# A change to a kernel

A Trainium2 kernel in raw Bass. Each change is traced through the code before it is run; then its result is given, and at the end why.

## The inputs

From the reference program:

~~~python
D_MODEL = 1024
BATCH = 1
SEQ = 512
DEPTH = 2
HEAD_DIM = 64
N_EVEN = (DEPTH + 1) // 2
N_ODD = DEPTH // 2
NORM_EPS = 1e-6
D_FF = ((8 * D_MODEL // 3 + 255) // 256) * 256
POOL_WINDOWS = (2, 4, 8, 16)
POOL_GROUPS = len(POOL_WINDOWS)
POOL_WIDTH = D_MODEL // 4
POOL_GC = POOL_WIDTH // POOL_GROUPS
ATTN_Q_HEADS = (3 * D_MODEL // 4) // HEAD_DIM
ATTN_KV_HEADS = ATTN_Q_HEADS // 3
GQA_GROUP = ATTN_Q_HEADS // ATTN_KV_HEADS
WINDOW = 128
ATTN_BLOCK = 128
ROPE_THETA = 10000.0
EVEN_IN = POOL_WIDTH + (ATTN_Q_HEADS + 2 * ATTN_KV_HEADS) * HEAD_DIM
EVEN_MIX = POOL_WIDTH + ATTN_Q_HEADS * HEAD_DIM
CONV_CH = D_MODEL // 2
CONV_K = 31
SSM_INNER = D_MODEL
SSM_HEAD_DIM = 64
SSM_HEADS = SSM_INNER // SSM_HEAD_DIM
SSM_GROUPS = 4
SSM_STATE = 128
SSM_CONV = 4
SSM_CHUNK = 128
SSM_XBC = SSM_INNER + 2 * SSM_GROUPS * SSM_STATE
ODD_IN = 2 * CONV_CH + SSM_INNER + SSM_XBC + 2 * SSM_HEADS
ODD_MIX = CONV_CH + SSM_INNER
GRID_W = 64
Q_BLOCK = 128
EPS = 1e-6
def setup_inputs(seed=0):
    out = dict(first_inputs(seed))
    for name, value in second_inputs(seed + 1).items():
        if name != "x":
            out[name + "_2"] = value
    return out
def setup_inputs(seed=0):
    import zlib
    import numpy as np
    out = dict(_drawn_inputs(seed))
    spreads = {}
    factors = {'ev_sink': 8.0,
     'cv_ln_b': 4.383,
     'ssm_conv_b': 2.782,
     'q_norm_g_2': 7.412,
     'k_norm_g_2': 7.501,
     'q_a_norm_g_2': 5.779}
    for name, (base, spread) in spreads.items():
        noise = np.random.default_rng([zlib.crc32(name.encode()), seed]).standard_normal(out[name].shape)
        drawn = base * np.exp(spread * noise) if base else spread * noise
        out[name] = jnp.asarray(drawn.astype(out[name].dtype))
    for name, factor in factors.items():
        out[name] = (out[name] * factor).astype(out[name].dtype)
    return out
~~~

## The kernel

This version passes the check below. Parts that the changes do not touch are left out, as marked.

~~~python
from contextlib import ExitStack
import concourse.bass as bass
import numpy as np
from concourse import mybir
P = 128
S = 512
D = 1024
KD = D // P
F = 2816
NF = F // P
EPS = 1e-6
RING = 6
# ... lines 13 to 23 left out
ACCS = 5
STAT, SPREAD = 5, 6
TURNED, HEADS = 5, (4, 7)
BEHIND = 3
F2 = 4096
NH = F2 // 2 // P
HD = 64
# ... lines 31 to 43 left out
QR, KR = 3, 2
# ... lines 45 to 53 left out
        self.tiles = 0
# ... lines 55 to 60 left out
        self.units = 0
# ... lines 62 to 64 left out
    def at(self, name):
        return self.marks.get(name, 0)
    def copy(self):
        k = Counts()
        k.blocks, k.tiles, k.hidden, k.sums, k.squares = self.blocks, self.tiles, self.hidden, self.sums, self.squares
        k.norms, k.xr, k.xn, k.units, k.heads = self.norms, self.xr, self.xn, self.units, self.heads
# ... lines 71 to 77 left out
        self.eng, self.sem, self.n = eng, sem, 0
# ... lines 79 to 84 left out
def build(nc, t, stop=99):
    with ExitStack() as ctx:
        def sb(name, shape, dt=F32):
            return ctx.enter_context(nc.sbuf_tensor(name, shape, dt))
        def sem(name):
            return ctx.enter_context(nc.semaphore(name))
# ... lines 91 to 139 left out
        b_tab, b_small, c_hi, c_lo, b_qk, b_va, b_rot, _, b_qn, b_qr, b_kn, b_kr, b_vb = over(
            "hh", *tab2, *head2, *mid2, ("b_qn", [P, 4, S], F32), ("b_qr", [P, 2, S], F32), ("b_kn", [P, 4, S], F32),
            ("b_kr", [P, S], F32), ("b_vb", [P, 4, S], F32))
# ... lines 143 to 152 left out
        bank = [ctx.enter_context(nc.psum_tensor(f"bank{i}", [P, S], F32)) for i in range(8)]
# ... lines 154 to 157 left out
        blocks_done, acc_drained = sem("blocks_done"), sem("acc_drained")
# ... lines 159 to 170 left out
        side_done, raw_copied, rotated = sem("side_done"), sem("raw_copied"), sem("rotated")
# ... lines 172 to 183 left out
        centered, normed, g_silu, g_rounded, g_split = (sem(n) for n in ("centered", "normed", "g_silu", "g_rounded", "g_split"))
        cb_summed, mean_ready, norm_copied = sem("cb_summed"), sem("mean_ready"), sem("norm_copied")
        turns_done, x_turned = sem("turns_done"), sem("x_turned")
        conv_squared, y_summed, y_rounded, y_split = (sem(n) for n in ("conv_squared", "y_summed", "y_rounded", "y_split"))
        xbc_drained, xbc_begun, g_made = sem("xbc_drained"), sem("xbc_begun"), sem("g_made")
# ... lines 189 to 194 stand in the diff
        def block_done(g):
            return g + 1
        def acc_free(n):
            return n + 1
        def drained(n):
            return ACCS + n + 1
        widths = []
        rounded = [0]
        def half(h):
            return slice(h * HALF, (h + 1) * HALF)
        def load(sp, g, src):
            if g >= RING:
                sp.wait_ge(blocks_done, block_done(g - RING))
# ... lines 208 to 214 left out
        def round_ahead(act, g):
            round_to(act, g + AHEAD + 1)
        def rest_block(pool, g):
            slot, width = g % RING, widths[g]
            pool.wait_ge(w_rounded, g + 1)
            for at in range(0, width, PIECE):
                part = slice(at, min(at + PIECE, width))
# ... lines 222 to 226 left out
        def three(pe, out, slot, k, hi, lo, first, last):
            wh, wl = w_hi[:, slot, k * P:(k + 1) * P], w_lo[:, slot, k * P:(k + 1) * P]
            pe.matmul(out, wh, hi, start=first, stop=False)
            pe.matmul(out, wh, lo, start=False, stop=False)
            return pe.matmul(out, wl, hi, start=False, stop=last)
        def products(pe, out, slot, hi, lo, first, last):
            for k in range(len(hi)):
                mm = three(pe, out, slot, k, hi[k], lo[k], first and k == 0, last and k == len(hi) - 1)
            mm.then_inc(blocks_done, 1)
        def sum_squares(pe, src, first, mean=0, to=STAT):
            for n in range(4):
                mm = pe.matmul(bank[to][:, n:n + 1], src[:, n * P:(n + 1) * P], meancol[:, mean:mean + 1],
                               start=first and n == 0, stop=True, skip_group_check=True)
# ... lines 240 to 252 left out
        def post_sums_pe(pe, e, h):
            pe.wait_ge(sum_used, 2 + e.sums)
            pe.wait_ge(y_squared, e.at("ysq") - 1 + h)
            for n in (2 * h, 2 * h + 1):
                tok = slice(n * P, (n + 1) * P)
                pe.matmul(bank[STAT][:, n:n + 1], sqsum[:, tok], meancol[:, 0:1], start=n == 0, stop=False,
                          skip_group_check=True)
                mm = pe.matmul(bank[STAT][:, n:n + 1], sq[:, 1, tok], meancol[:, 0:1], start=False, stop=True,
# ... lines 261 to 279 left out
        def tail_pe(pe, k, e, parts):
            T, g = k.tiles, k.blocks
            for h in range(2):
                pe.wait_ge(acc_drained, acc_free(T + h))
                n = 0
                for b, (hi, lo) in enumerate(parts):
# ... lines 286 to 295 left out
                    if h == 1:
                        mm.then_inc(blocks_done, 1)
# ... lines 298 to 301 left out
        def tail_square_act(act, c, e, h, y=None):
            if y is not None:
                act.wait_ge(acc_drained, drained(e.tiles - 2 + h))
                src = y[:, KD - 1, half(h)]
            else:
                act.wait_ge(*((half_done, e.at("half")) if h == 0 else (blocks_done, block_done(e.blocks - 1))))
                src = bank[(e.tiles - 2 + h) % ACCS][:, 0:HALF]
            act.activation(sq[:, 1, half(h)], src, ACT.Square).then_inc(y_squared, 1)
        def tail_copy_dve(dve, e, h, y, added):
            src = bank[(e.tiles - 2 + h) % ACCS][:, 0:HALF]
            if added:
                dve.wait_ge(*((half_done, e.at("half")) if h == 0 else (blocks_done, block_done(e.blocks - 1))))
# ... lines 314 to 317 left out
        def grow_dve(dve, ch, e, gain, y, added, short, low):
# ... lines 319 to 331 left out
            for i in range(2 * KD):
# ... lines 333 to 338 left out
                if i == (5 if short else 6):
                    post_rstd_dve(dve, e, 1)
                    dve.wait_ge(acc_drained, drained(e.tiles - 1))
# ... lines 342 to 345 left out
        def last_dve(dve, e, gain, y, added):
# ... lines 347 to 357 left out
            for i in range(2 * KD):
# ... lines 359 to 367 left out
                if i == 6:
                    post_rstd_dve(dve, e, 1)
                    dve.wait_ge(acc_drained, drained(e.tiles - 1))
# ... lines 371 to 403 left out
        def pre_act(act, e, gain, first, y=None, short=False):
            c, L = e.copy(), e.blocks
# ... lines 406 to 432 left out
        def pre_pe(pe, e, first, opened):
            B, T = e.blocks, e.tiles
# ... lines 435 to 437 left out
            for j in range(opened):
                pe.wait_ge(acc_drained, acc_free(T + j))
# ... lines 440 to 447 left out
            def low(i, tiles):
                h, k = divmod(i, KD)
                pe.wait_ge(xl_ready, c.xn + i + 1)
                for j in tiles:
                    out, slot = bank[(T + j) % ACCS][:, half(h)], (B + j) % RING
                    mm = pe.matmul(out, w_hi[:, slot, k * P:(k + 1) * P], xl[:, k, half(h)], start=False, stop=k == KD - 1)
                    if i == 2 * KD - 1:
                        mm.then_inc(blocks_done, 1)
# ... lines 456 to 474 left out
            for j in range(opened, FIRST):
                pe.wait_ge(acc_drained, acc_free(T + j))
# ... lines 477 to 484 left out
                mm.then_inc(blocks_done, 1)
# ... lines 486 to 497 left out
        def squares_pool(pool, ch, src, which, ready, done=None):
# ... lines 499 to 531 left out
        def y_act(act, c, m, y):
            act.wait_ge(sum_used, c.sums + m + 1)
            act.wait_ge(acc_drained, drained(c.tiles + m))
# ... lines 535 to 540 left out
        def y_dve(dve, c, m, blk):
            dve.wait_ge(blocks_done, block_done(blk))
# ... lines 543 to 560 left out
        def ffn_pe(pe, c, e):
            B, T = c.blocks, c.tiles
            for j in range(FIRST, 2 * NF):
                pe.wait_ge(acc_drained, acc_free(T + j))
# ... lines 565 to 569 left out
            for m in range(KD - 1):
                pe.wait_ge(acc_drained, acc_free(k.tiles))
                for b, nk in enumerate(DOWN):
                    if m == 0:
                        pe.wait_ge(hl_done, 2 + c.hidden + 8 * b + nk)
                    products(pe, bank[k.tiles % ACCS][:], take_block(pe, k), *down[b], b == 0, b == 2)
                k.tiles += 1
            tail_pe(pe, k, e, down)
        def ffn_act(act, c, e):
            B, T, H = c.blocks, c.tiles, c.hidden
            for n in range(NF):
                for j in (2 * n, 2 * n + 1):
                    round_ahead(act, B + j)
                act.wait_ge(acc_drained, drained(T + 2 * n))
# ... lines 584 to 589 left out
        def ffn_dve(dve, ch, c):
            B, T, H = c.blocks, c.tiles, c.hidden
            for n in range(NF):
                dve.wait_ge(blocks_done, block_done(B + 2 * n))
# ... lines 594 to 596 left out
                dve.wait_ge(blocks_done, block_done(B + 2 * n + 1))
# ... lines 598 to 600 left out
                dve.wait_ge(acc_drained, drained(T + 2 * n + 1))
# ... lines 602 to 613 left out
        def stream_sp(sp, g, arr, n, at=None, then=None):
# ... lines 615 to 621 left out
        def xs_of(hi, lo, n, first=0):
            return [hi[:, first + k, :] for k in range(n)], [lo[:, first + k, :] for k in range(n)]
        def take_block(pe, c):
            g = c.blocks
            pe.wait_ge(w_rest, g + 1)
            c.blocks += 1
            return g % RING
        def project(pe, c, tile, parts):
            pe.wait_ge(acc_drained, acc_free(tile))
            for b, (hi, lo) in enumerate(parts):
                products(pe, bank[tile % ACCS][:], take_block(pe, c), hi, lo, b == 0, b == len(parts) - 1)
        def y_begin(dve, ch):
            ch.link(dve.memset(sqsum[:], 0.0))
        def out_pe(pe, c, e, parts, first=0):
            for m in range(first, KD - 1):
# ... lines 637 to 646 left out
            tail_act(act, c, g0 + nblk * KD - 1, nblk)
        def out_dve(dve, ch, c, nblk, g0, y, first=0):
            if first == 0:
                y_begin(dve, ch)
            for m in range(first, KD - 1):
# ... lines 652 to 663 stand in the diff
                        idle_pe(pe, bank[HEADS[1]], 10)
                    if g >= 2:
                        pe.wait_ge(probs_ready, g - 1)
                    for side in range(2):
                        mm = pe.matmul(scores[g % 2][:, side, 0:u["keys"]], u["q"][side], u["k"][side],
                                       start=u["opens"], stop=u["closes"], skip_group_check=True)
                    for side in range(2):
                        for at, mask in u["masks"]:
# ... lines 672 to 675 left out
                if 0 <= s - BEHIND < n:
                    u, g = units[s - BEHIND], c.units + s - BEHIND
# ... lines 678 to 692 left out
                            mm.then_inc(scores_ready, 1)
                if 0 <= s - BEHIND - 1 < n:
                    u, g = units[s - BEHIND - 1], c.units + s - BEHIND - 1
                    pe.wait_ge(copied_a, g + 1)
                    pe.wait_ge(copied_b, g + 1)
# ... lines 698 to 703 stand in the diff
                            mm = pe.matmul(bank[HEADS[hd % 2]][side * HD:(side + 1) * HD, u["n"] * P:(u["n"] + 1) * P],
# ... lines 705 to 713 stand in the diff
                    dve.wait_ge(scores_ready, g + 1)
                    if g >= 4:
                        dve.wait_ge(probs_scaled, g - 3)
                    ch.link(dve.reduce_max(r[:, 0:2], scores[g % 2][:, :, 0:u["keys"]], mybir.AxisListType.X))
                    if u["nsink"] is not None:
                        ch.link(dve.scalar_tensor_tensor(out=r[:, 2:4], in0=r[:, 0:2], scalar=-u["scale"], in1=u["nsink"],
                                                         op0=ALU.mult, op1=ALU.min))
                        dve.tensor_tensor(r[:, 6:8], r[:, 2:4], u["nsink"], ALU.subtract).then_inc(rowmax_ready, 1)
                    elif u["col"] is not None:
                        dve.tensor_tensor(r[:, 2:4], r[:, 0:2], stat[:, 1, 8 + u["col"]:10 + u["col"]], ALU.mult)\
                           .then_inc(rowmax_ready, 1)
                    else:
                        dve.tensor_scalar(r[:, 2:4], r[:, 0:2], -u["scale"], None, ALU.mult).then_inc(rowmax_ready, 1)
                if 0 <= s - 1 < n:
                    u, g = units[s - 1], c.units + s - 1
                    r = red[:, g % 4, :]
                    dve.wait_ge(probs_ready, g + 1)
                    if u["nsink"] is not None:
                        ch.link(dve.tensor_tensor(r[:, 4:6], r[:, 4:6], r[:, 6:8], ALU.add))
                    dve.reciprocal(r[:, 8:10], r[:, 4:6]).then_inc(sums_inverted, 1)
                if 0 <= s - BEHIND < n:
                    u, g = units[s - BEHIND], c.units + s - BEHIND
                    dve.wait_ge(turned_b, g + 1)
                    if g >= 2:
                        dve.wait_ge(attended, g - 1)
                    dve.tensor_copy(turned[g % 2][:, 1, 0:u["keys"]], bank[TURNED + 1][:, 0:u["keys"]]).then_inc(copied_b, 1)
                e = s - BEHIND - 2
                if 0 <= e < n and units[e]["n"] == 3:
                    u, hd = units[e], c.heads + units[e]["head"]
                    dve.wait_ge(head_rounded, hd + 1)
                    dve.tensor_tensor(u["lo"], bank[HEADS[hd % 2]][:], u["hi"].bitcast(F32), ALU.subtract)\
                       .then_inc(head_split, 1)
        def attend_act(act, c, units, turned):
            n = len(units)
            for s in range(n + BEHIND + 2):
                if 0 <= s - BEHIND < n:
                    u, g = units[s - BEHIND], c.units + s - BEHIND
# ... lines 751 to 753 left out
                    act.activation(turned[g % 2][:, 0, 0:u["keys"]], bank[TURNED][:, 0:u["keys"]], ACT.Copy)\
# ... lines 755 to 769 left out
                e = s - BEHIND - 1
                if 0 <= e < n and units[e]["n"] == 3:
                    u, g, hd = units[e], c.units + e, c.heads + units[e]["head"]
                    act.wait_ge(attended, g + 1)
                    act.activation(u["hi"], bank[HEADS[hd % 2]][:], ACT.Copy).then_inc(head_rounded, 1)
# ... lines 775 to 785 left out
        def even_units():
            units = []
            for j, pair in enumerate(EVEN_PAIRS):
                keys = pair[0] // 3 // 2
                for n in range(NB):
                    lo, hi = max(n - 1, 0), min(n + 1, NB - 1)
                    halves = (slice(0, HD), slice(HD, P))
# ... lines 793 to 803 left out
        def even_sp(sp, c):
            def tables():
                if c.blocks:
                    sp.wait_ge(blocks_done, block_done(c.blocks - 1))
# ... lines 808 to 810 left out
            stream_sp(sp, c.blocks, t["ev_in"], 12, RING - 1, tables)
            stream_sp(sp, c.blocks + 12, t["ev_out"], 8)
        def even_end(c):
# ... lines 814 to 817 left out
            c.add("rotated", 8)
            attend_end(c, even_units())
            out_end(c)
        def even_pe(pe, c, e):
            k = Counts()
            k.blocks = c.blocks + FIRST
            for n, (kind, i) in list(enumerate(EVEN_ORDER))[FIRST:]:
# ... lines 825 to 828 left out
                elif kind == "turn":
                    pe.wait_ge(acc_drained, acc_free(tile))
                    pe.wait_ge(acc_drained, drained(c.tiles + EVEN_ORDER.index(("val", i))))
# ... lines 832 to 834 left out
                elif kind == "rot":
                    pe.wait_ge(acc_drained, acc_free(tile))
# ... lines 837 to 839 left out
                else:
                    pe.wait_ge(acc_drained, acc_free(tile))
# ... lines 842 to 844 left out
            pe.wait_ge(acc_drained, drained(c.tiles + len(EVEN_ORDER) - 1))
            pe.wait_ge(rotated, 8)
            units = even_units()
            B, T = c.blocks + 12, c.tiles + len(EVEN_ORDER)
            def columns_of(ks):
                for q in ks:
                    for m in range(OPEN):
                        mm = three(pe, bank[(T + m) % ACCS][:], (B + m) % RING, q, m_hi[:, q, :], m_lo[:, q, :],
                                   q == 0, q == KD - 1)
                        if q == KD - 1:
                            mm.then_inc(blocks_done, 1)
# ... lines 856 to 867 left out
        def even_act(act, c):
            g = c.blocks
            for n, (kind, i) in enumerate(EVEN_ORDER):
# ... lines 871 to 874 left out
                if kind == "lin" and i >= 2:
                    act.wait_ge(blocks_done, block_done(g - 1))
                    act.activation(raw[:, i % 4, :], bank[(c.tiles + n) % ACCS][:], ACT.Copy).then_inc(raw_copied, 1)
                if kind == "grp":
                    act.wait_ge(acc_drained, drained(c.tiles + n))
# ... lines 880 to 884 left out
        def even_dve(dve, ch, c):
# ... lines 886 to 891 left out
            def tables():
# ... lines 893 to 895 left out
            def pools(i):
                dve.wait_ge(acc_drained, drained(c.tiles + 1))
# ... lines 898 to 908 left out
            for n, (kind, i) in enumerate(EVEN_ORDER):
                src = bank[(c.tiles + n) % ACCS][:]
                if kind == "lin" and i < 2:
                    dve.wait_ge(blocks_done, block_done(c.blocks + i))
# ... lines 913 to 922 left out
                elif kind == "rot":
                    side += 1
                    dve.wait_ge(side_done, side)
                    if i >= 4:
                        dve.wait_ge(rotated, i - 3)
                    dve.tensor_tensor(tmp[:, i % 2, :], src, e_tab[:, S:2 * S], ALU.mult).then_inc(acc_drained, 1)
                    dve.wait_ge(acc_drained, drained(c.tiles + n))
                    dve.tensor_tensor(e_qk[:, i - 2, :], e_qk[:, i - 2, :], tmp[:, i % 2, :], ALU.add)\
                       .then_inc(rotated, 1)
                elif kind == "grp":
                    side += 1
                    dve.wait_ge(side_done, side)
                    dve.wait_ge(rotated, sum(k == "rot" for k, _ in EVEN_ORDER[:n]))
# ... lines 936 to 944 left out
                else:
                    dve.wait_ge(blocks_done, block_done(c.blocks + 10 + i))
# ... lines 947 to 949 left out
            dve.wait_ge(acc_drained, drained(c.tiles + len(EVEN_ORDER) - 1))
            dve.wait_ge(rotated, 8)
# ... lines 952 to 968 left out
        def odd_sp(sp, c):
            def tables():
                sp.wait_ge(blocks_done, block_done(c.blocks - 1))
# ... lines 972 to 978 left out
        def odd_pool(pool, c):
# ... lines 980 to 1008 left out
            pool.wait_ge(acc_drained, drained(c.tiles + len(ORDER_ODD) - 1))
# ... lines 1010 to 1051 left out
        def odd_pe(pe, c, e):
# ... lines 1053 to 1055 left out
            for at, (kind, n) in enumerate(ORDER_ODD):
# ... lines 1057 to 1062 left out
                pe.wait_ge(acc_drained, acc_free(tile))
# ... lines 1064 to 1071 left out
                for q in range(4):
                    tok = slice(q * P, (q + 1) * P)
# ... lines 1074 to 1080 left out
            pe.wait_ge(acc_drained, drained(T - 2))
# ... lines 1082 to 1091 left out
            def scan(p, half):
                head, st = units[2 * p]
                out, wide = bank[outs[head // 2 % 2]], S - st * P
                if half == 0:
# ... lines 1096 to 1098 left out
                    if p == 1:
                        pe.wait_ge(acc_drained, drained(T - 1))
# ... lines 1101 to 1147 left out
            B = c.blocks + ODD_LINS
            first = [bank[(T + m) % ACCS][:] for m in range(2)]
# ... lines 1150 to 1167 left out
            for m in range(2):
# ... lines 1169 to 1171 left out
                mm.then_inc(blocks_done, 2)
            (gh, gl), (yh, yl) = xs_of(g_hi, g_lo, CONV_T), xs_of(xh, xl, KD)
            hi, lo = gh + yh, gl + yl
            pe.wait_ge(acc_drained, acc_free(T + 2))
# ... lines 1176 to 1181 left out
            mm.then_inc(blocks_done, 2)
            k.blocks, k.tiles = B + 6, T + 3
            out_pe(pe, k, e, [(hi[0:8], lo[0:8]), (hi[8:], lo[8:])], 3)
        def odd_act(act, c):
            act.wait_ge(odd_loaded, 32)
            act.activation(o_a[:, 0:1], o_small[0:32, ALOG:ALOG + 1], ACT.Exp).then_inc(a_ready, 1)
            B, T = c.blocks, c.tiles
# ... lines 1189 to 1193 left out
            for at, (kind, n) in enumerate(ORDER_ODD):
# ... lines 1195 to 1213 left out
                if n < 2 * CONV_T and n % 2 == 1:
                    i = n // 2
                    act.wait_ge(acc_drained, drained(T + n))
# ... lines 1217 to 1222 left out
                elif n > 2 * CONV_T + 16:
# ... lines 1224 to 1226 left out
                    act.wait_ge(acc_drained, drained(T + at))
# ... lines 1228 to 1268 left out
            act.wait_ge(acc_drained, drained(T + len(ORDER_ODD) - 1))
# ... lines 1270 to 1282 left out
        def odd_dve(dve, ch, c):
            B, T = c.blocks, c.tiles
# ... lines 1285 to 1307 left out
            for at, (kind, n) in enumerate(ORDER_ODD):
# ... lines 1309 to 1313 left out
                if kind == "ta":
                    dve.wait_ge(side_done, side + 1)
                    dve.tensor_copy(o_at, src[:, 0:P]).then_inc(acc_drained, 1)
                    dve.wait_ge(acc_drained, drained(T + at))
                    dve.scalar_tensor_tensor(out=o_bt, in0=o_at, scalar=-1.0, in1=o_at, op0=ALU.mult, op1=ALU.min).then_inc(dt_arg, 1)
                    continue
                if kind == "tb":
# ... lines 1321 to 1323 left out
                    dve.wait_ge(acc_drained, drained(T + at))
# ... lines 1325 to 1340 left out
                dve.wait_ge(blocks_done, block_done(B + n))
# ... lines 1342 to 1378 left out
                elif n == 2 * CONV_T + 16:
# ... lines 1380 to 1382 left out
                    dve.wait_ge(acc_drained, drained(T + at))
# ... lines 1384 to 1412 left out
            for s in range(1, n + LAG + 2, 2):
# ... lines 1414 to 1419 left out
                if s < n:
# ... lines 1421 to 1425 left out
                    for part, cols in ((slice(0, wide), slice(st * P, S)), (slice(wide, 640), slice(0, (st + 1) * P))):
# ... lines 1427 to 1455 left out
            dve.wait_ge(blocks_done, block_done(B + LAST + 3))
# ... lines 1457 to 1464 left out
        LINS2 = NORMS2 + [("kr", 0), ("va", 0)]
        CQ, KV, GK, GQ = 0, 1, 2, 3
        ORDER2 = NORMS2[:5] + [("add", CQ), ("add", KV), ("qk", 4), ("qk", 0), ("sum", CQ), ("sum", KV)]
        ORDER2 += [("sum", GK), ("qk", 1), ("spread", RAWS), ("spread", RAWS + 1), ("rot", 0)]
# ... lines 1469 to 1475 stand in the diff
        ROTS2 = [item for item in ORDER2 if item[0] in ("rot", "rotkr", "rotup")]
        SIDES2 = 3 + 1
        UP_TILES = (2, 2, 2)
        def mix2_blocks():
            return [1024] * len(LINS2) + [n * QR * P for n in UP_TILES] + [1024, 1024] + [1024] * (3 * KD) + [1024] * KD
        def grouped_units():
            halves = (slice(0, HD), slice(HD, P))
            return [dict(q=[b_qk[half, j, n * P:(n + 1) * P] for half in halves], k=[b_qk[half, 4, :] for half in halves],
                         opens=True, closes=True, joint=None, head=j,
                         keys=S, col=8 * j + 2 * n, n=n, nsink=None, masks=[],
                         v=[[b_va[:, m * P + half.start:m * P + half.stop] for m in range(4)] for half in halves],
                         hi=ya_hi[:, j, :], lo=ya_lo[:, j, :])
                    for j in range(4) for n in range(4)]
        def latent_units():
            halves = (slice(0, HD), slice(HD, P))
            rows = [slice(32 * i, 32 * i + 32) for i in range(4)]
            return [dict(q=[b_qn[half, j, n * P:(n + 1) * P] for half in halves], k=[b_kn[half, j, :] for half in halves],
                         opens=j % 2 == 0, closes=j % 2 == 1, head=4 + j,
                         joint=[(b_qr[r, j // 2, n * P:(n + 1) * P], b_kr[r, :]) for r in rows] if j % 2 == 0 else None,
                         keys=S, scale=QK ** -0.5, col=None, n=n, nsink=None, masks=[],
                         v=[[b_vb[:, j, m * P + side * HD:m * P + (side + 1) * HD] for m in range(4)] for side in range(2)],
                         hi=yb_hi[:, j, :], lo=yb_lo[:, j, :])
                    for first in (0, 2) for n in range(4) for j in (first, first + 1)]
        mix2_turned = [tmp, b_turned]
        def mix2_sp(sp, c, i):
            def tables():
                sp.wait_ge(blocks_done, block_done(c.blocks - 1))
# ... lines 1503 to 1505 left out
            stream_sp(sp, g, t["b_in"][i], len(LINS2), RING - 1, tables)
            g += len(LINS2)
# ... lines 1508 to 1514 left out
        def mix2_end(c):
            c.blocks += len(mix2_blocks())
            c.tiles += len(TILES2)
            c.add("side", SIDES2 + len(ROTS2))
            c.add("rotated", len(ROTS2))
# ... lines 1520 to 1524 left out
            attend_end(c, grouped_units())
            attend_end(c, latent_units())
            c.tiles += 4 * KD
            c.add("tables", 1)
            out_end(c)
        def stat_cols(i):
            return slice(8 * i, 8 * i + 8) if i < RAWS else slice(8 * RAWS + 4 * (i - RAWS), 8 * RAWS + 4 * (i - RAWS) + 4)
# ... lines 1532 to 1534 left out
        ROOTS2 = {GK: slice(32, 48), GQ + 3: slice(0, 32)}
        def rotated_tile(kind, i):
            if kind == "rotkr":
                return b_kr[:], ("kr", 0)
            if kind == "rotup":
                return b_qr[:, i, :], ("upr", i)
            return b_qk[:, i, :], ("qk", i) if i < 4 else ("spread", i)
        def mix2_pe(pe, c, e):
            k = c.copy()
            k.blocks += FIRST
            kn_slot = vb_slot = None
            def sums(s):
                if s < GK:
                    pe.wait_ge(c_added, 2 * c.at("tables") + s + 1)
# ... lines 1549 to 1553 left out
                for n in range(4):
                    tok = slice(n * P, (n + 1) * P)
                    if s < GK:
                        mm = pe.matmul(bank[STAT][:, col + n:col + n + 1], src[:, tok], meancol[:, mean:mean + 1],
                                       start=s == 0 and n == 0, stop=True, skip_group_check=True)
                    else:
                        mm = pe.matmul(bank[STAT][:, col + 2 * n:col + 2 * n + 2], src[:, tok], meancol[:, 4:6],
# ... lines 1561 to 1563 left out
            for kind, i in ORDER2:
# ... lines 1565 to 1574 left out
                elif kind == "turn":
                    pe.wait_ge(acc_drained, acc_free(tile))
                    pe.wait_ge(acc_drained, drained(c.tiles + TILES2.index(("va", 0))))
# ... lines 1578 to 1580 left out
                elif kind == "spread":
                    pe.wait_ge(acc_drained, acc_free(tile))
# ... lines 1583 to 1592 left out
                elif kind in ("rot", "rotkr", "rotup"):
# ... lines 1594 to 1596 left out
                    pe.wait_ge(acc_drained, acc_free(tile))
                    pe.wait_ge(acc_drained, drained(c.tiles + TILES2.index(made)))
                    pe.wait_ge(tables_loaded, 48 + 32 * (c.at("tables") + 1))
                    pe.matmul(out, turn, src, start=True, stop=True).then_inc(side_done, 1)
                elif kind in ("upr", "upn"):
                    u = UPS2.index((kind, i))
                    pe.wait_ge(acc_drained, acc_free(tile))
                    if u == 0:
                        pe.wait_ge(xl_ready, c.xn + QR + KR)
                    if u % 2 == 0:
                        up_slot = take_block(pe, k)
# ... lines 1608 to 1613 left out
                    mm.then_inc(blocks_done if u % 2 else up_done, 1)
                elif kind == "kn":
                    pe.wait_ge(acc_drained, acc_free(tile))
                    if i == 0:
                        kn_slot = take_block(pe, k)
                    for q in range(KR):
                        at = (i * KR + q) * P
                        wh, wl = w_hi[:, kn_slot, at:at + P], w_lo[:, kn_slot, at:at + P]
                        pe.matmul(out, wh, c_hi[:, QR + q, :], start=q == 0, stop=False)
# ... lines 1623 to 1643 stand in the diff
                    pe.wait_ge(head_split, c.heads + len(units) // 4 - 1)
# ... lines 1645 to 1651 stand in the diff
                if m == 0:
                    pe.wait_ge(head_split, c.heads + len(units) // 4)
                slot = take_block(pe, k)
                for q, (hi, lo) in enumerate(((ya_hi, ya_lo), (yb_hi, yb_lo))):
                    pe.wait_ge(acc_drained, acc_free(k.tiles))
# ... lines 1657 to 1663 left out
                    if q:
                        mm.then_inc(blocks_done, 1)
                    k.tiles += 1
            slots = []
            pe.wait_ge(merged_split, KD * (c.at("tables") + 1) - 1)
            for q in range(2):
                pe.wait_ge(acc_drained, acc_free(k.tiles + q))
                slots.append(take_block(pe, k))
                for j in range(KD - 1):
                    three(pe, bank[(k.tiles + q) % ACCS][:], slots[q], j, mm_hi[:, j, :], mm_lo[:, j, :], j == 0, False)
            pe.wait_ge(merged_split, KD * (c.at("tables") + 1))
            for q in range(2):
                three(pe, bank[(k.tiles + q) % ACCS][:], slots[q], KD - 1, mm_hi[:, KD - 1, :], mm_lo[:, KD - 1, :], False, True)\
                    .then_inc(blocks_done, 1)
            k.tiles += 2
            out_pe(pe, k, e, [xs_of(mm_hi, mm_lo, KD)], 2)
        def mix2_act(act, c, layer):
            g = c.blocks
            T = c.tiles
            n = -1
            for kind, i in ORDER2:
                if kind == "sum" and i in ROOTS2:
                    act.wait_ge(squares_summed, c.squares + i + 1)
                    act.activation(stat[:, 0, ROOTS2[i]], bank[STAT][:, ROOTS2[i]], ACT.Sqrt, bias=EPS).then_inc(std_ready, 1)
# ... lines 1688 to 1694 stand in the diff
                    q = NORMS2.index((kind, i))
                    act.wait_ge(acc_drained, drained(T + n))
                    if q >= 5:
                        act.wait_ge(squares_summed, c.squares + max(q - 5 - KR, KV) + 1)
                    dst = b_qk[:, i, :] if kind == "qk" else c_raw[:, i if kind == "cq" else QR + i, :]
                    act.activation(b_sq(q), dst, ACT.Square).then_inc(x_squared, 1)
                elif kind == "spread" and i >= RAWS:
                    for q in range(QR if i == RAWS else KR):
                        j = q if i == RAWS else QR + q
                        if q == (QR if i == RAWS else KR) - 1:
                            act.wait_ge(acc_drained, drained(T + n))
# ... lines 1706 to 1711 stand in the diff
            G = KD * c.at("tables")
            for m in range(KD):
                for q in range(2):
                    round_ahead(act, g)
                    g += 1
                    act.wait_ge(acc_drained, drained(T + 4 * m + q))
                    act.activation(work[:, q, :], work[:, q, :], ACT.Sigmoid,
                                   bias=b_small[:, 8 + KD * q + m:9 + KD * q + m]).then_inc(gate_ready, 1)
                round_ahead(act, g)
# ... lines 1721 to 1725 left out
        def mix2_dve(dve, ch, c):
            T, B, L = c.tiles, c.blocks, c.at("tables")
            side, rots = c.at("side"), c.at("rotated")
            dve.wait_ge(tables_loaded, 48 + 32 * (L + 1))
            xn = c.xn
            n, lins = -1, 0
            for kind, i in ORDER2:
                if kind == "add":
                    first, many = (0, QR) if i == CQ else (QR, KR)
                    dve.wait_ge(x_squared, c.at("sq") + first + many)
                    for q in range(first + 1, first + many):
                        ins = dve.tensor_tensor(b_sq(first), b_sq(first), b_sq(q), ALU.add)
                        if q < first + many - 1:
                            ch.link(ins)
                    ins.then_inc(c_added, 1)
                if kind == "sum":
                    if i in ROOTS2:
                        dve.wait_ge(std_ready, c.at("std") + 1 + list(ROOTS2).index(i))
# ... lines 1744 to 1752 left out
                if (kind, i) in LINS2:
                    dve.wait_ge(blocks_done, block_done(B + lins))
# ... lines 1755 to 1790 left out
                elif kind in ("rot", "rotkr", "rotup"):
# ... lines 1792 to 1795 left out
                    dve.wait_ge(rotated, rots - 1)
                    dve.tensor_tensor(work[:, 0, :], src[:], b_tab[:, sin:sin + S], ALU.mult).then_inc(acc_drained, 1)
                    if kind == "rot" and i < 4:
                        dve.wait_ge(x_squared, c.at("sq") + NORMS2.index(("qk", i)) + 1)
                        ch.link(dve.scalar_tensor_tensor(out=dst, in0=dst, scalar=b_small[:, 0:1],
                                                         in1=b_tab[:, COS_A:COS_A + S], op0=ALU.mult, op1=ALU.mult))
                    else:
                        ch.link(dve.tensor_tensor(dst, dst, b_tab[:, cos:cos + S], ALU.mult))
                    dve.tensor_tensor(dst, dst, work[:, 0, :], ALU.add).then_inc(rotated, 1)
                elif kind in ("upr", "upn"):
                    u = UPS2.index((kind, i))
# ... lines 1807 to 1828 stand in the diff
                for q in range(2):
                    dve.wait_ge(blocks_done, block_done(g + 3 * m + q))
                    dve.tensor_tensor(work[:, q, :], bank[(T + 4 * m + q) % ACCS][:], factor, ALU.mult).then_inc(acc_drained, 1)
                dve.wait_ge(gate_ready, 2 * (G + m) + 2)
                dve.wait_ge(blocks_done, block_done(g + 3 * m + 2))
# ... lines 1834 to 1837 left out
                dve.wait_ge(acc_drained, drained(T + 4 * m + 3))
# ... lines 1839 to 1855 left out
        def ffn2_pe(pe, c, e):
            k = c.copy()
            for part in range(2):
# ... lines 1859 to 1863 left out
                for m in range(KD - part):
                    pe.wait_ge(acc_drained, acc_free(k.tiles))
                    for b in range(2):
                        if m == 0:
                            pe.wait_ge(hl_done, 2 + c.hidden + NH * part + 8 * (b + 1))
                        products(pe, bank[k.tiles % ACCS][:], take_block(pe, k), *down[b], b == 0, b == 1)
                    k.tiles += 1
            tail_pe(pe, k, e, down)
        def ffn2_act(act, c, e):
            B, T, H = c.blocks, c.tiles, c.hidden
            for part in range(2):
                for j in range(NH):
                    round_ahead(act, B + j)
                    act.wait_ge(acc_drained, drained(T + j))
# ... lines 1878 to 1883 left out
                if part == 0:
                    for j in range(2 * KD):
                        round_ahead(act, B + j)
# ... lines 1887 to 1891 left out
        def ffn2_dve(dve, ch, c):
            B, T, H = c.blocks, c.tiles, c.hidden
            for part in range(2):
                for j in range(NH):
                    dve.wait_ge(blocks_done, block_done(B + j))
# ... lines 1897 to 1908 left out
                for m in range(KD - part):
                    dve.wait_ge(blocks_done, block_done(B + 2 * m + 1))
# ... lines 1911 to 1920 left out
        for kind, _ in PHASES:
# ... lines 1922 to 1956 left out
        def _(pool):
# ... lines 1958 to 1960 left out
            pool.affine_select(out=ident[:], in_=ident[:], compare_op=ALU.not_equal, fill=1.0, base=0,
                               pattern=[[-1, P]], channel_multiplier=1).then_inc(pool_made, 1)
            for n, (kind, i) in enumerate(PHASES):
# ... lines 1964 to 1967 left out
                elif kind in ("even", "mix2"):
                    before = 12 + AHEAD if kind == "even" else len(LINS2) + 4 + AHEAD
# ... lines 1970 to 2085 left out
def rotation(n, width, first=0):
# ... lines 2087 to 2102 left out
def lay_out(a):
    r = {}
    r["x"] = np.ascontiguousarray(a["x"][0].T.reshape(KD, P, S).transpose(1, 0, 2))
    gate, up, down = a["ffn_w_gate"], a["ffn_w_up"], a["ffn_w_down"]
# ... lines 2107 to 2148 left out
    for i in range(2):
# ... lines 2150 to 2156 left out
        kn, vb = (np.ascontiguousarray(kv[:, :, j]).reshape(KR * P, 8 * HD) for j in range(2))
# ... lines 2158 to 2183 left out
~~~

## The check

Each version is built for the chip and then run in the instruction-level simulator with its race detector on. The run must end, and the outputs must be finite and agree with the reference within bounds. A version can fail by a data race, a semaphore race, a deadlock, NaN or inf, wrong values, a read of memory that it has not written, or a refusal by the build. The simulator fills memory that was never written with NaN and refuses most reads of bytes that still belong to an earlier tile.

## Change 1, to the kernel above

~~~diff
--- before.py
+++ after.py
@@ -189,6 +189,7 @@
         conv_made, conv_copied = sem("conv_made"), sem("conv_copied")
         decays_spread, exps_ready, weighted = sem("decays_spread"), sem("exps_ready"), sem("weighted")
         scanned, pair_read, gated = sem("scanned"), sem("pair_read"), sem("gated")
+        vb_done, vb_copied = sem("vb_done"), sem("vb_copied")
         up_done, rstd2_ready, cn_ready = sem("up_done"), sem("rstd2_ready"), sem("cn_ready")
         gate_ready, merged, merged_rounded, merged_split = (sem(n) for n in ("gate_ready", "merged", "merged_rounded", "merged_split"))
         block = ctx.enter_context(nc.Block())
@@ -652,12 +653,14 @@
                 dve.wait_ge(blocks_done, block_done(g0 + nblk * m + nblk - 1))
                 dve.tensor_copy(y[:, m, :], bank[(c.tiles + m) % ACCS][:]).then_inc(acc_drained, 1)
                 y_sum(dve, c, m)
-        def attend_pe(pe, c, units, turned, fill):
+        def attend_pe(pe, c, units, turned, fill, early=()):
             n = len(units)
             for s in range(n + BEHIND + 1):
                 if s in fill:
                     pe.wait_ge(probs_ready, c.units + n)
                     fill[s]()
+                if s in early:
+                    early[s]()
                 if s < n:
                     u, g = units[s], c.units + s
                     if s == 2:
@@ -698,6 +701,8 @@
                     hd = c.heads + u["head"]
                     if u["n"] == 0 and hd >= 2:
                         pe.wait_ge(head_split, hd - 1)
+                    if early and s - BEHIND - 1 in (0, 4):
+                        pe.wait_ge(vb_copied, 4 * c.at("tables") + (3 if s == BEHIND + 1 else 4))
                     many = u["keys"] // P
                     for j in range(many):
                         for side in range(2):
@@ -705,9 +710,11 @@
                                            u["v"][side][j], turned[g % 2][:, side, j * P:(j + 1) * P],
                                            start=j == 0, stop=j == many - 1, skip_group_check=True)
                     mm.then_inc(attended, 1)
-        def attend_dve(dve, ch, c, units, turned):
+        def attend_dve(dve, ch, c, units, turned, early=()):
             n = len(units)
             for s in range(n + BEHIND + 3):
+                if s in early:
+                    early[s]()
                 if s < n:
                     u, g = units[s], c.units + s
                     r = red[:, g % 4, :]
@@ -1469,7 +1476,7 @@
         ORDER2 += [("qk", 2), ("spread", 4), ("sum", GQ), ("rot", 1), ("qk", 3), ("rot", 4), ("sum", GQ + 1)]
         ORDER2 += [("kr", 0), ("sum", GQ + 2), ("rot", 2), ("va", 0), ("sum", GQ + 3), ("rotkr", 0)]
         ORDER2 += [("upr", 0), ("rot", 3), ("upr", 1), ("turn", 0), ("upn", 0), ("rotup", 0), ("upn", 1), ("rotup", 1)]
-        ORDER2 += [("upn", 2), ("upn", 3)] + [("kn", i) for i in range(4)] + [("vb", i) for i in range(4)]
+        ORDER2 += [("upn", 2), ("upn", 3)] + [("kn", i) for i in range(4)]
         STEPS2 = ("sum", "add")
         TILES2 = [item for item in ORDER2 if item[0] not in STEPS2]
         UPS2 = [item for item in ORDER2 if item[0] in ("upr", "upn")]
@@ -1623,21 +1630,22 @@
                         pe.matmul(out, wh, c_lo[:, QR + q, :], start=False, stop=False)
                         mm = pe.matmul(out, wl, c_hi[:, QR + q, :], start=False, stop=q == KR - 1)
                     mm.then_inc(blocks_done if i == 3 else up_done, 1)
-                else:
-                    pe.wait_ge(acc_drained, acc_free(tile))
-                    if i == 0:
-                        vb_slot = take_block(pe, k)
-                    tok = slice(i * P, (i + 1) * P)
+            pe.wait_ge(acc_drained, drained(c.tiles + len(TILES2) - 1))
+            pe.wait_ge(rotated, c.at("rotated") + len(ROTS2))
+            k.tiles = c.tiles + len(TILES2)
+            units = grouped_units() + latent_units()
+            vb_slot = take_block(pe, k)
+            def values(first):
+                for i in (first, first + 1):
+                    tok, out = slice(i * P, (i + 1) * P), bank[HEADS[i % 2]][:]
+                    if i >= 2:
+                        pe.wait_ge(vb_copied, 4 * c.at("tables") + i - 1)
                     for q in range(KR):
                         wh, wl = (w[:, vb_slot, q * S:(q + 1) * S] for w in (w_hi, w_lo))
                         pe.matmul(out, c_hi[:, QR + q, tok], wh, start=q == 0, stop=False)
                         pe.matmul(out, c_hi[:, QR + q, tok], wl, start=False, stop=False)
                         mm = pe.matmul(out, c_lo[:, QR + q, tok], wh, start=False, stop=q == KR - 1)
-                    mm.then_inc(blocks_done if i == 3 else up_done, 1)
-            pe.wait_ge(acc_drained, drained(c.tiles + len(TILES2) - 1))
-            pe.wait_ge(rotated, c.at("rotated") + len(ROTS2))
-            k.tiles = c.tiles + len(TILES2)
-            units = grouped_units() + latent_units()
+                    mm.then_inc(blocks_done if i == 3 else vb_done, 1)
             late = k.tiles % ACCS in HEADS
             def gate():
                 if k.tiles % ACCS in HEADS:
@@ -1645,7 +1653,7 @@
                 project(pe, k, k.tiles, [xs_of(xh, xl, KD)])
                 k.tiles += 1
             attend_pe(pe, k, units, mix2_turned, {len(units) + BEHIND: gate} if late else
-                      {len(units) + BEHIND - 1: gate, len(units) + BEHIND: gate})
+                      {len(units) + BEHIND - 1: gate, len(units) + BEHIND: gate}, {2: lambda: values(0), 3: lambda: values(2)})
             for m in range(KD):
                 for _ in range(2 if m else 1 if late else 0):
                     gate()
@@ -1688,7 +1696,7 @@
                 if kind in STEPS2:
                     continue
                 n += 1
-                if (kind, i) in LINS2 or (kind in ("upr", "upn") and UPS2.index((kind, i)) % 2 == 0) or (kind in ("kn", "vb") and i == 0):
+                if (kind, i) in LINS2 or (kind in ("upr", "upn") and UPS2.index((kind, i)) % 2 == 0) or (kind, i) == ("kn", 0):
                     round_ahead(act, g + (1 if g < c.blocks + OPEN else 0))
                     g += 1
                 if kind in ("qk", "cq", "kv"):
@@ -1706,6 +1714,8 @@
                         else:
                             act.wait_ge(cn_ready, (QR + KR - 2) * c.at("tables") + (q if i == RAWS else QR - 1 + q) + 1)
                         act.activation(c_hi[:, j, :], tmp[:, j % 2, :], ACT.Copy).then_inc(xh_ready, 1)
+            round_ahead(act, g)
+            g += 1
             k = c.copy()
             attend_act(act, k, grouped_units() + latent_units(), mix2_turned)
             T += len(TILES2)
@@ -1807,22 +1817,21 @@
                     if u % 2:
                         dve.wait_ge(blocks_done, block_done(B + len(LINS2) + u // 2))
                     else:
-                        dve.wait_ge(up_done, 9 * L + u // 2 + 1)
+                        dve.wait_ge(up_done, 6 * L + u // 2 + 1)
                     dve.tensor_copy(b_qr[:, i, :] if kind == "upr" else b_qn[:, i, :], src[:]).then_inc(acc_drained, 1)
                 elif kind == "kn":
                     if i == 3:
                         dve.wait_ge(blocks_done, block_done(B + len(LINS2) + 3))
                     else:
-                        dve.wait_ge(up_done, 9 * L + 3 + i + 1)
+                        dve.wait_ge(up_done, 6 * L + 3 + i + 1)
                     dve.tensor_copy(b_kn[:, i, :], src[:]).then_inc(acc_drained, 1)
-                elif kind == "vb":
-                    if i == 3:
-                        dve.wait_ge(blocks_done, block_done(B + len(LINS2) + 4))
-                    else:
-                        dve.wait_ge(up_done, 9 * L + 6 + i + 1)
-                    dve.tensor_copy(b_vb[:, :, i * P:(i + 1) * P], src[:].rearrange("p (j v) -> p j v", v=P)).then_inc(acc_drained, 1)
             k = c.copy()
-            attend_dve(dve, ch, k, grouped_units() + latent_units(), mix2_turned)
+            def values(first):
+                for i in (first, first + 1):
+                    dve.wait_ge(*((blocks_done, block_done(B + len(LINS2) + 4)) if i == 3 else (vb_done, 3 * L + i + 1)))
+                    dve.tensor_copy(b_vb[:, :, i * P:(i + 1) * P], bank[HEADS[i % 2]][:].rearrange("p (j v) -> p j v", v=P))\
+                       .then_inc(vb_copied, 1)
+            attend_dve(dve, ch, k, grouped_units() + latent_units(), mix2_turned, {2: lambda: values(0), 3: lambda: values(2)})
             T += len(TILES2)
             G, g = KD * L, B + len(LINS2) + 5
             for m in range(KD):
~~~

### Trace

1. The hunks, in order.
 - Semaphores `vb_done` and `vb_copied` are added.
 - `attend_pe` gains `early`, run before the unit's scores, and waits on `vb_copied` before the product step of units 0 and 4.
 - `attend_dve` gains `early`, run at the start of a trip.
 - `ORDER2` loses four `vb` items, so `TILES2` shrinks by 4.
 - In `mix2_pe` the value products move to `values(first)`, into `bank[HEADS[i % 2]]` (banks 4 and 7), incrementing `vb_done` or `blocks_done`.
 - The call to `attend_pe` passes `{2: values(0), 3: values(2)}`.
 - `mix2_act` loses the `vb` condition and gains one `round_ahead` before attention.
 - `mix2_dve` uses `6 * L` in place of `9 * L` and copies values to `b_vb` from banks 4 and 7 through the same trips 2 and 3.

2. Semaphore counts. `UPS2` holds 6 items, and the odd ones increment `blocks_done`, so `up_done` gets 3 from them. `kn` gives 3 more for i = 0..2. That is 6 per layer, which fits `6 * L + u // 2 + 1` and `6 * L + 3 + i + 1`. `vb_done` gets 3 per layer (i = 0, 1, 2), which fits `3 * L + i + 1`. `vb_copied` gets 4 per layer, which fits `4 * c.at("tables")`. `k` comes from `c.copy()`; the copying of the marks is left out, though `attend_pe` needs only the same mark. The counts agree.

3. Blocks. The value block is index `len(LINS2) + 4`: after LINS2 come 3 up blocks, then `kn` at +3 and vb at +4. `take_block` is called once, and i = 3 increments `blocks_done` once. DVE waits `block_done(B + len(LINS2) + 4)` for i = 3. The later base `g = B + len(LINS2) + 5` still holds. ACT makes one `round_ahead` in place of the removed one, at the same g, before `attend_act`. Could PE's wait on `w_rest` for this block starve? Rounding runs ahead of g, and the call for g precedes attention in ACT's stream without needing any score. No cycle shows in the printed lines.

4. Is there a deadlock between PE and DVE? PE trip 2 issues values 0 and 1 with no new wait. DVE trip 2 waits for `vb_done` 3L+1 and 3L+2, then copies. PE trip 3 waits `vb_copied` 4L+1 for i = 2 (bank 4) and 4L+2 for i = 3 (bank 7). DVE reaches its trip 2 after trip 1, which needs scores of unit 1 and probabilities of unit 0, both already issued by PE. DVE trip 3 first copies values 2 and 3, which PE trip 3 issues before the scores of unit 3. The chain advances.

5. Are banks 4 and 7 free when value 0 starts? Bank 4 is also accumulator tile bank 4 of `ACCS` = 5. PE waits `drained(c.tiles + len(TILES2) - 1)` first, so all linear tiles were copied. Bank 7 carries heads only, among the printed users, and earlier heads were read before `head_split`, which PE waited on before merging. Both are free of earlier readers.

6. What happens to bank 7 after value 1? The line order inside trip s = 2 of `attend_pe` is:
 - `if s in early: early[s]()`, which runs `values(0)`: i = 0 into bank 4, i = 1 into `bank[HEADS[1]]` = bank 7, with `vb_done` incremented by the last matmul.
 - `if s < n:`, then `if s == 2:`, then `idle_pe(pe, bank[HEADS[1]], 10)`.
 Hunk 2 ends at old line 663 with `if s == 2:`, and the printed line directly after is the `idle_pe` call, so the call belongs to that condition. Its target is bank 7. The body of `idle_pe` is left out; its PE argument, bank and count name filler matmuls, and a matmul must write PSUM, here the passed bank.

7. Is there any wait between value 1 and the filler? `values(0)` has waits only for i >= 2. The next printed wait in trip 2, `pe.wait_ge(probs_ready, g - 1)`, stands after `idle_pe`, and concerns ACT's probabilities rather than the DVE copy. So PE goes from the value-1 matmuls straight into filler matmuls in bank 7. DVE meanwhile passes `vb_done >= 3L + 2` and runs `tensor_copy(b_vb[:, :, P:2P], bank[7])` over the whole bank. The `vb_copied` increment of that copy is first waited for by PE in trip 3 at i = 3, after the filler. Nothing orders the filler's writes with the DVE read. The Trainium skill's PSUM page says a TensorE write and a VectorE read in one bank and quadrant at once raise `PSUM_COLLISION`, and engines are not ordered without a semaphore.

8. Could the filler also destroy the value? A filler matmul that starts a group overwrites the columns it names in bank 7. If PE runs them before DVE copies, value tokens 128..255 in `b_vb` would be wrong. That is the same fault seen as values; the unordered pair exists on any schedule. The old order was harmless: bank 7 had no content or reader at trip 2, since head 1 of bank 7 starts later.

9. The head products. Units 0..3 are head 0 on `HEADS[hd % 2]` = bank 4 (the head counts are presumably even per phase; `grouped_units` and `latent_units` give 8). Before unit 0 PE waits `vb_copied` 4L+3, so value 2 has left bank 4. Before unit 4 it waits 4L+4, so value 3 has left bank 7. These close properly. `b_vb` is first read by latent unit 16, after the 4L+4 wait.

10. Sources and destination. `c_hi` and `c_lo` must live until PE trip 3. The first `turned` writes come from transposes that PE issues in trip 3 after `values(2)`, so they are ordered even under an overlay of `b_turned`, whose placement is left out. `b_vb` sits in the same `over` list as before. PE writes fp32 in one bank, DVE reads PSUM and writes SBUF: legal. `block` output of 512 columns fits one bank.

11. Gate tiles. `T` moves down by 4 tiles on all engines through `len(TILES2)`. `late = k.tiles % ACCS in HEADS` is computed from the new number, and `gate` tests the bank too. No mismatch shows.

12. Weighing. The counts, block order and head-bank waits hold. The filler call on `bank[HEADS[1]]` at s = 2 follows value 1 with no wait for its DVE copy, on every schedule and in each mix2 layer. The forecast is that the race detector reports PE's write against DVE's read of bank 7; wrong values would rank behind it. The remaining doubt is the unseen body of `idle_pe`.

Verdict before the run: it fails with a data race (chance of passing: 7 in 100).

### Result

The version failed with a data race.

~~~text
PsumBankConflict: PSUM bank conflict (core 0): DVE READ(bank7) and the earlier PE WRITE(bank7) both use PSUM bank 7, partitions 0-31, and nothing orders them: the earlier instruction is PE instruction #10190 and engine DVE is only synchronized with PE instructions through #10180.
Prior Instruction I-15988 :  PE Matmult out=[dt.float32@bank7_set:[[512, 128], [1, 128]]] in=[dt.float32@ident_set:[[128, 128], [1, 128]], dt.float32@ident_set:[[128, 128], [1, 128]]] start_tensor_calc=True stop_tensor_calc=True tile_size=(128, 128) tile_position=(0, 0) 
Current Instruction I-30864 : DVE TensorCopy wait:S[vb_done]>=2 out=[dt.float32@b_vb_set+128:[[2048, 128], [512, 4], [1, 128]]] in=[dt.float32@bank7_set:[[512, 128], [1, 512]]]  update:S[vb_copied]++1
~~~

## Trying a fix

Steps 6 and 7 found this. PE #10190, `I-15988`, multiplies `ident` by `ident` into bank 7; DVE `I-30864`, waiting `vb_done` >= 2, reads value 1 there, synchronized only through #10180. The filler must precede `early`; then `vb_done` orders it before the copy.

~~~diff
--- before.py
+++ after.py
@@ -660,10 +660,10 @@
                     pe.wait_ge(probs_ready, c.units + n)
                     fill[s]()
-                if s in early:
-                    early[s]()
                 if s < n:
                     u, g = units[s], c.units + s
                     if s == 2:
                         idle_pe(pe, bank[HEADS[1]], 10)
+                    if s in early:
+                        early[s]()
                     if g >= 2:
                         pe.wait_ge(probs_ready, g - 1)
~~~

PE now issues the filler, then values 0 and 1, whose increments of `vb_done` come after every filler write. Value 1 starts its own group, so the filler's data is overwritten. Both early trips, 2 and 3, lie below `n`, and no count or wait changes. The next PE write to bank 7 waits for `vb_copied`. The remaining risk is an unseen overlay of `c_hi` or `c_lo`, now read later, or a left-out wait. A pass is likely. Chance of passing: 82 in 100.

The patched version passed the check.

The run confirms that with the filler ahead of `early`, DVE's wait on `vb_done` orders the filler's writes and those of value 1 before the copy of value 1; the patched version was not run on a chip. The patch cures the fault and keeps both the value tiles and the filler, which now stands before the values instead of between them and the scores. "The filler must precede `early`" is too strong: a wait on `vb_copied` before the filler would also order the pair. The left-out overlay lines caused no failure.

## Why change 1 failed

The deciding rule is the check's and the PSUM page's: a PE write and a DVE read of one bank and quadrant need an order between them, whichever columns they touch. In the kernel before the change the filler was harmless, because the value tiles were ordinary `TILES2` tiles in the `ACCS` = 5 accumulator banks, and PE waited for `drained(c.tiles + len(TILES2) - 1)` before attention.

On a chip (not run), overlap could raise `PSUM_COLLISION`, and a starting filler could overwrite the value without overlap.

The trace in hindsight. The forecast was right. Steps 6 and 7 decided it. Two side claims are false. Step 5 says that bank 7 carries heads only among the printed users, but the printed `idle_pe(pe, bank[HEADS[1]], 10)` also writes it, as step 6 then finds. Step 4 says that PE issued the probabilities of unit 0, but they come from ACT, as step 7 says. Neither changes the forecast.

Recounted: `up_done` 3 + 3 = 6 per layer, `vb_done` 3, `vb_copied` 4; waits 4L+1 and 4L+2 in trip 3, 4L+3 before unit 0, 4L+4 before unit 4; first `b_vb` read at unit 16.

Step 6 rested on the left-out body of `idle_pe`; the message settles it with the `ident` matmul into bank 7. Step 9 guessed the head counts "presumably even". Steps 3 and 10 left rounding and overlay lines open. The patched version keeps those parts and passes the check, which settles them for the simulator only.

To carry over. When live data is moved into a PSUM bank that held none at that point, list every existing access to that bank, reads and filler matmuls included, that nothing orders either before the new producer's writes or after their copy.
